# A change to a kernel

A Trainium2 kernel in raw Bass. Each change is traced through the code before it is run; then its result is given, and at the end why.

## The inputs

From the reference program:

~~~python
D_MODEL = 1024
BATCH = 1
SEQ = 256
DEPTH = 2
GRID_W = 64
CTX_LEN = 256
N_MIXERS = 2
HEAD_DIM = 64
DA_HEADS = D_MODEL // (2 * HEAD_DIM)
NA_HEADS = D_MODEL // HEAD_DIM
NA_WIN_ROWS = 8
NA_WIN_COLS = 16
D_FF = ((8 * D_MODEL + 3 * 256 - 1) // (3 * 256)) * 256
ROPE_THETA = 10000.0
Q_BLOCK = 128
EPS = 1e-6
DEPTH_2 = 1
D_CONV = D_MODEL
CONV_WIDTH = 3
MLA_HEADS = 8
QK_NOPE = 128
QK_ROPE = 64
V_HEAD = 128
Q_LORA = 256
KV_LORA = 128
MEM_LEN = 256
MEM_HEADS = 4
MEM_HEAD_DIM = D_MODEL // MEM_HEADS
N_EXPERTS = 16
EXPERT_FF = 1024
CAPACITY_FACTOR = 2
IN_COLS = 3 * D_CONV + Q_LORA + KV_LORA + QK_ROPE + 2 * D_MODEL
_drawn_inputs = setup_inputs
def setup_inputs(seed=0):
    out = dict(first_inputs(seed))
    for name, value in second_inputs(seed + 1).items():
        if name != "x":
            out[name + "_2"] = value
    return out
def setup_inputs(seed=0):
    import zlib
    import numpy as np
    out = dict(_drawn_inputs(seed))
    spreads = {}
    factors = {'norm_mix': 2.88,
     'da_lambda_q1': 4.303,
     'da_lambda_k1': 8.0,
     'da_subln': 3.575,
     'na_rpb': 8.0,
     'norm_mix_g_2': 2.962,
     'conv_b_2': 5.307,
     'q_norm_g_2': 8.0,
     'kv_norm_g_2': 8.0,
     'b_gate_2': 5.979,
     'norm_mem_g_2': 8.0,
     'norm_memkv_g_2': 8.0,
     'norm_moe_g_2': 3.894,
     'norm_final_g_2': 2.828}
    for name, (base, spread) in spreads.items():
        noise = np.random.default_rng([zlib.crc32(name.encode()), seed]).standard_normal(out[name].shape)
        drawn = base * np.exp(spread * noise) if base else spread * noise
        out[name] = __import__('jax').numpy.asarray(drawn.astype(out[name].dtype))
    for name, factor in factors.items():
        out[name] = (out[name] * factor).astype(out[name].dtype)
    return out
~~~

## The kernel

This version passes the check below. Parts that the changes do not touch are left out, as marked.

~~~python
from contextlib import ExitStack
import itertools
import numpy as np
import concourse.bass as bass
from concourse import mybir
F32 = mybir.dt.float32
I32 = mybir.dt.int32
U32 = mybir.dt.uint32
ALU = mybir.AluOpType
ACT = mybir.ActivationFunctionType
AX = mybir.AxisListType
P = 128
D = 1024
KC = D // P
CTX = 256
LAT = 256
# ... lines 17 to 34 left out
UNIT = KC * P
# ... lines 36 to 39 left out
DOUBLE = 2 * UNIT
WIDE = FC // 2 * P
PLAIN, PLAIN_IN = 6, 2
# ... lines 43 to 59 left out
    def __init__(self, name, weights, units, chunks, owner, width=UNIT, share=None, halves=0, plain=0, paired=False,
                 closes=None, skip=None):
        self.name, self.weights, self.units, self.chunks, self.owner, self.width = (
            name, weights, units, chunks, owner, width)
# ... lines 64 to 81 left out
def plan():
# ... lines 83 to 108 left out
    unit = chunk = a = d = k = pairs = 0
    for s in stages:
        s.u0, s.c0, s.a0, s.d0, s.k0 = unit, chunk, a, d, k
# ... lines 112 to 129 left out
        self.eng, self.sem, self.n = eng, sem, 0
# ... lines 131 to 134 left out
def diffusion_moe_kernel(nc, t, out):
    st = plan()
    ctx = ExitStack()
    with ctx:
        def sb(name, shape, dt=F32):
            return ctx.enter_context(nc.sbuf_tensor(name, shape, dt))
        def sem(name):
            return ctx.enter_context(nc.semaphore(name))
        ring_all = sb("ring", [P, SLOTS * WIDE + UNIT])
        ring = ring_all[:, 0:SLOTS * WIDE].rearrange("p (s n) -> p s n", s=SLOTS)
# ... lines 145 to 167 left out
        ps = ctx.enter_context(nc.psum_tensor("ps", [P, 8, 512], F32))
# ... lines 169 to 205 left out
        weight_sums = {
# ... lines 207 to 276 left out
        early = [big[:, j * DOUBLE:(j + 1) * DOUBLE] for j in range(6)]
# ... lines 278 to 333 left out
        s_used = sem("unit_used")
# ... lines 335 to 366 left out
        s_ropeD = sem("rotation_used")
        s_conv = sem("conv_ready")
        s_sel = sem("first_choices")
# ... lines 370 to 375 stand in the diff
        s_pq = sem("products_of_sums")
        s_p1sb = sem("first_product_in_sbuf")
        s_up = sem("up_of_pair")
# ... lines 379 to 410 left out
        s_pair = sem("choice_of_pair")
# ... lines 412 to 442 left out
        for n, (name, src, dst, nk, T, g, inv, m) in enumerate(norms):
# ... lines 444 to 446 left out
            later = name in ("n1l", "n2l")
# ... lines 448 to 509 left out
        def pair_bank(s, m):
            return 3 * ((m + (s.name in ("qk0", "down1"))) % 2)
# ... lines 512 to 523 left out
        def order(s, m):
            return s.m0 + m - s.plain
# ... lines 526 to 536 left out
        def _(sp):
            sp.dma_start(cols[:, :], t["cols"]).then_inc(s_mem, 16)
            sp.dma_start(memT, t["memT"]).then_inc(s_mem, 16)
            def stream(src, u0, off, n, width):
                full = n // SLOTS if n > 3 * SLOTS and u0 >= SLOTS else 0
                def load(i, j):
                    s = (u0 + j) % SLOTS
                    if u0 + j >= SLOTS or not isinstance(i, int):
                        sp.wait_ge(s_used, i * SLOTS + (u0 + j - SLOTS + 1))
# ... lines 546 to 552 left out
            def early_units(a, b):
                for j in range(a, b):
                    sp.dma_start(early[j], experts["down"][4 * (j % 2) + j // 2]).then_inc(s_early, 16)
            for s in st.values():
                if s.name == "memo":
                    sp.wait_ge(s_used, st["mix"].u0 + 8)
# ... lines 559 to 577 left out
            def last_units(i, base, pair):
                for h in range(2):
                    for e in range(2):
                        n = base + 22 + e
                        if h == 0:
                            sp.wait_ge(s_used, i * 24 + (u0 + n - EXPERT_SLOTS + 1))
# ... lines 584 to 587 left out
            def pair_units(i, base, pair, parts, last=False):
                for part, name in enumerate(parts):
                    for j in range(8):
# ... lines 591 to 595 left out
                        if base + n >= EXPERT_SLOTS:
                            sp.wait_ge(s_used, i * 24 + (u0 + base + n - EXPERT_SLOTS + 1))
                        elif at == 0:
                            sp.wait_ge(s_used, st["mla"].u0 + 8)
                        elif at == 1:
                            sp.wait_ge(s_osb, JOBS["mla"][3])
                        elif 2 <= at < 8:
                            sp.wait_ge(s_used, ring_needs[at - 2][0])
                        elif at == 8:
                            sp.wait_ge(s_part, NORM["nmoe"]["n"] + 1)
                        elif at == 9:
# ... lines 607 to 609 left out
                        elif at == EXPERT_SLOTS - 1:
# ... lines 611 to 613 left out
            pair_units(0, -AHEAD, 0, ("gate", "up"))
            with sp.Fori(0, NE // 2 - 2) as i:
                pair_units(i, 16 - AHEAD, 1, ("gate", "up", "down"))
            pair_units(NE // 2 - 2, 16 - AHEAD, 1, ("gate", "up", "down"), last=True)
# ... lines 618 to 625 left out
        def _(pool):
# ... lines 627 to 639 left out
            pool.wait_ge(s_used, st["down0h"].u0)
# ... lines 641 to 648 left out
                        bass.AP(rpb_copies.tensor, (rr - r + 7) * RPB_C + 15,
                                [[table - 1, GRID_W], [RPB_R * RPB_C, HEADS], [1, GRID_W]])).then_inc(s_bias, 16)
            bias0 = COL["b_gate"][0]
            pool.dma_start(gate_row, bass.AP(t["cols"].tensor, bias0, [[1, 16], [NCOLS, P], [1, 1]]),
                           allow_slow_non_contiguous=True).then_inc(s_gcopy, 16)
            pool.wait_ge(s_gcopy, 16)
            pool.wait_ge(s_used, st["winq"].u0)
            pool.dma_start(gate_bias, bass.AP(gate_row.tensor, 0, [[0, P], [1, 16 * P]])).then_inc(s_brow, 16)
            pool.wait_ge(s_ropeD, 8)
            pool.dma_start(cst[:, CONST["cos"][0]:CONST["sin"][1]], t["rope2"]).then_inc(s_tab, 16)
            pool.wait_ge(s_osb, JOBS["mem"][3])
            pool.dma_start(own, t["own"]).then_inc(s_tab, 16)
            pool.wait_ge(s_scat, 1)
            pool.dma_start(grow, bass.AP(t["final2"].tensor, 0, [[0, P], [1, D]])).then_inc(s_grow, 16)
        @block.tensor
        def _(pe):
# ... lines 665 to 673 left out
            def bank_free(s, i, c, per=0):
# ... lines 675 to 678 left out
                elif s.owner == "AD":
                    base, sm = (s.a0, s_freeA) if c % 2 == 0 else (s.d0, s_freeD)
                    pe.wait_ge(sm, i * (per // 2) + (base + c // 2 - 2 + 1))
                elif s.owner == "A":
# ... lines 683 to 687 left out
            def computed(s, c, mm):
                if s.raises(c)[0] == "used":
                    mm.then_inc(s_used, s.share[1])
                else:
                    mm.then_inc(s_chunk, 1)
            def rows(s, rhs, T, nk=KC, per_chunk=1, ready=None, between=None, straight=False):
                kper = nk // per_chunk
                rest = s.units % SLOTS if s.units > 3 * SLOTS and not straight else s.units
                if rest < 4 and between and s.units > rest:
                    rest += SLOTS
                def unit(i, j):
                    c, part = j // per_chunk, j % per_chunk
                    landed(s.u0, i, j)
                    if part == 0:
                        bank_free(s, i, c, SLOTS // per_chunk)
                    for k in range(kper):
                        kk = part * kper + k
                        if ready and j < per_chunk:
                            pe.wait_ge(ready[0], ready[1] + kk)
                        mm = pe.matmul(ps[:, bank(s, c), 0:T], ring[:, slot(s.u0, j), k * P:(k + 1) * P], rhs(kk),
                                       start=kk == 0, stop=kk == nk - 1)
                    mm.then_inc(s_used, 1)
# ... lines 710 to 719 left out
            def seven(s, ready=None, between=None, lead=True):
                T1, T2, T3, T4 = token_sums[s.name]
                def product(m, dst, weights, tokens, first=True, last=True):
                    for k in range(4):
                        mm = pe.matmul(dst, weights[:, k * P:(k + 1) * P], tokens(k), start=first and k == 0,
                                       stop=last and k == 3)
                    return mm
                def parts(m):
                    b = pair_bank(s, m)
                    gate, up = ring[:, slot(s.u0, 2 * m), 0:UNIT], ring[:, slot(s.u0, 2 * m + 1), 0:UNIT]
                    return gate, up, ps[:, b, 0:LAT], ps[:, b + 1, 0:LAT], ps[:, b + 1, LAT:TOK], ps[:, b + 2, 0:LAT], \
                        ps[:, b + 2, LAT:TOK]
                def first(m):
                    gate, up, p1, p6, p7, p4, p5 = parts(m)
                    landed(s.u0, 0, 2 * m)
                    if m >= 2:
                        pe.wait_ge(s_freeA, s.a0 + m - 1)
                    elif s.plain:
                        pe.wait_ge(s_freeD, s.d0)
                    else:
                        pe.wait_ge(s_freeA, s.a0)
                    for k in range(4):
                        if m == 0 and ready:
                            pe.wait_ge(ready[0], ready[1] + k)
                        mm = pe.matmul(p1, gate[:, k * P:(k + 1) * P], xn[:, k, 0:CTX], start=k == 0, stop=False,
                                       skip_group_check=True)
                    mm.then_inc(s_p1, 1)
                def second(m):
                    gate, up, p1, p6, p7, p4, p5 = parts(m)
                    pe.wait_ge(s_p1sb, order(s, m) + 1)
                    for k in range(4, KC):
                        if m == 0 and ready:
                            pe.wait_ge(ready[0], ready[1] + k)
                        mm = pe.matmul(p1, gate[:, k * P:(k + 1) * P], xn[:, k, 0:CTX], start=False, stop=k == KC - 1,
                                       skip_group_check=True)
                    mm.then_inc(s_p2, 1)
                def others(m):
                    gate, up, p1, p6, p7, p4, p5 = parts(m)
                    S1, S2, S4 = weight_sums[s.name][m % 2]
                    landed(s.u0, 0, 2 * m + 1)
                    if m == s.plain:
                        pe.wait_ge(s_tsum, 2 * list(token_sums).index(s.name) + 1)
                    pe.wait_ge(s_wsum, order(s, m) + 1)
# ... lines 763 to 765 left out
                    if m == s.plain:
                        pe.wait_ge(s_tsum, 2 * list(token_sums).index(s.name) + 2)
                    product(m, p7, up[:, 0:512], lambda k: T3[:, k, :]).then_inc(s_pq, 1)
# ... lines 769 to 774 left out
                    mm.then_inc(s_pq, 1)
                def last(m):
                    gate, up, p1, p6, p7, p4, p5 = parts(m)
                    S1, S2, S4 = weight_sums[s.name][m % 2]
                    pe.wait_ge(s_up, order(s, m) + 1)
                    for k in range(4):
                        mm = pe.matmul(p5, S4[:, k * P:(k + 1) * P], xn[:, 4 + k, lat], start=False, stop=k == 3,
                                       skip_group_check=True)
                    mm.then_inc(s_used, 2)
# ... lines 784 to 793 left out
                if s.plain:
                    early, late = slice(0, CTX), lat
# ... lines 796 to 802 left out
                    plain(1, 1, late).then_inc(s_used, 2)
# ... lines 804 to 817 left out
            def seven_narrow(s, tokens, ready, clear, between=None):
                T1, T2, T3, T4 = token_sums[s.name]
                early, later = slice(0, P), slice(P, LAT)
                tsums = 2 * list(token_sums).index(s.name)
                def product(dst, weights, moving, first=True, last=True):
                    for k in range(4):
                        mm = pe.matmul(dst, weights[:, k * P:(k + 1) * P], moving(k), start=first and k == 0,
                                       stop=last and k == 3, skip_group_check=not (first and last))
                    return mm
                def parts(m):
                    b = pair_bank(s, m)
                    gate, up = ring[:, slot(s.u0, 2 * m), 0:UNIT], ring[:, slot(s.u0, 2 * m + 1), 0:UNIT]
                    return gate, up, ps[:, b, 0:P], ps[:, b + 1, 0:P], ps[:, b + 1, P:LAT], ps[:, b + 2, 0:P], \
                        ps[:, b + 2, P:LAT]
                def first(m):
                    gate, up, p1, p6, p7, p4, p5 = parts(m)
                    landed(s.u0, 0, 2 * m)
                    if m >= 2:
                        pe.wait_ge(s_freeA, s.a0 + m - 1)
                    else:
                        pe.wait_ge(s_freeD, clear[m])
                    for k in range(4):
                        if m == 0:
                            pe.wait_ge(ready[0], ready[1] + k)
                        mm = pe.matmul(p1, gate[:, k * P:(k + 1) * P], tokens[:, k, early], start=k == 0, stop=False,
                                       skip_group_check=True)
                    mm.then_inc(s_p1, 1)
                def second(m):
                    gate, up, p1, p6, p7, p4, p5 = parts(m)
                    pe.wait_ge(s_p1sb, order(s, m) + 1)
                    for k in range(4, KC):
                        if m == 0:
                            pe.wait_ge(ready[0], ready[1] + k)
                        mm = pe.matmul(p1, gate[:, k * P:(k + 1) * P], tokens[:, k, early], start=False,
                                       stop=k == KC - 1, skip_group_check=True)
                    mm.then_inc(s_p2, 1)
                def others(m):
                    gate, up, p1, p6, p7, p4, p5 = parts(m)
                    S1, S2, S4 = weight_sums[s.name][m % 2]
                    landed(s.u0, 0, 2 * m + 1)
                    pe.wait_ge(s_wsum, order(s, m) + 1)
                    if m == 0:
                        pe.wait_ge(s_freeD, s.d0)
                        pe.wait_ge(s_tsum, tsums + 1)
                    product(p6, S2, lambda k: T2[:, k // 2, k % 2, :])
                    if m == 0:
                        pe.wait_ge(s_tsum, tsums + 2)
                    product(p7, up[:, 0:512], lambda k: T3[:, k // 2, k % 2, :]).then_inc(s_pq, 1)
                    if m >= 2:
                        pe.wait_ge(*later_done(s, m - 2))
                    product(p4, up[:, 512:UNIT], lambda k: T4[:, k // 2, k % 2, :])
                    product(p5, S1, lambda k: T1[:, k // 2, k % 2, :], first=False, last=False).then_inc(s_pq, 1)
                def last(m):
                    gate, up, p1, p6, p7, p4, p5 = parts(m)
                    S4 = weight_sums[s.name][m % 2][2]
                    pe.wait_ge(s_up, order(s, m) + 1)
                    product(p5, S4, lambda k: tokens[:, 4 + k, later], first=False).then_inc(s_used, 2)
# ... lines 875 to 887 left out
            def seven_down(s, between):
                def tokens_of(half, sl):
                    return lambda k: hid[:, 11 * half + k, sl]
                early, late = slice(0, CTX), lat
                def product(dst, weights, tokens, first=True, last=True):
                    for k in range(11):
                        mm = pe.matmul(dst, weights(k), tokens(k), start=first and k == 0, stop=last and k == 10,
                                       skip_group_check=not (first and last))
                    return mm
                def unit(m, j):
                    return lambda k: ring[:, slot(s.u0, 4 * m + j), k * P:(k + 1) * P]
                def sums(name):
                    return lambda k: down_sum(name, k)
                def first(m):
                    b = pair_bank(s, m)
                    landed(s.u0, 0, 4 * m)
                    if m < 2:
                        pe.wait_ge(s_freeA, s.a0 - 1 + m)
                        pe.wait_ge(s_freeD, s.d0 - 1 + m)
                    else:
                        pe.wait_ge(*later_done(s, m - 2))
                    product(ps[:, b, 0:LAT], unit(m, 0), tokens_of(0, early), last=False).then_inc(s_p1, 1)
                def second(m):
                    b = pair_bank(s, m)
                    landed(s.u0, 0, 4 * m + 1)
                    if m == 0:
                        pe.wait_ge(s_freeD, s.d0)
                    pe.wait_ge(s_p1sb, order(s, m) + 1)
                    product(ps[:, b, 0:LAT], unit(m, 1), tokens_of(1, early), first=False).then_inc(s_p2, 1)
# ... lines 917 to 919 left out
                def others(m):
                    b = pair_bank(s, m)
                    pe.wait_ge(s_wsum, order(s, m) + 1)
                    product(ps[:, b + 1, 0:LAT], sums("S2"), sums("T2"))
                    product(ps[:, b + 1, LAT:TOK], unit(m, 2), sums("T3")).then_inc(s_pq, 1)
                    product(ps[:, b + 2, LAT:TOK], sums("S1"), sums("T1"), first=False, last=False).then_inc(s_pq, 1)
                    if m == 0:
                        second(1)
                    pe.wait_ge(s_up, order(s, m) + 1)
                    product(ps[:, b + 2, LAT:TOK], sums("S4"), tokens_of(1, late), first=False).then_inc(s_used, 4)
# ... lines 930 to 933 left out
                second(0)
                between(1)
                for m in range(3):
                    if m == 0:
                        pe.wait_ge(s_tsum, tsums + 1)
                    fourth(m)
                    if m == 0:
                        pe.wait_ge(s_tsum, tsums + 2)
                    elif m == 1:
                        first(2)
                    else:
                        second(2)
                    others(m)
            def narrow_down(s, before):
                T1, T2, T3, T4 = token_sums[s.name]
                early, later = slice(0, P), slice(P, LAT)
                tsums = 2 * list(token_sums).index(s.name)
                def product(dst, weights, moving, first=True, last=True):
                    for k in range(11):
                        mm = pe.matmul(dst, weights(k), moving(k), start=first and k == 0, stop=last and k == 10,
                                       skip_group_check=not (first and last))
                    return mm
                def tokens_of(half, sl):
                    return lambda k: hid[:, 11 * half + k, sl]
                def unit(m, j):
                    return lambda k: ring[:, slot(s.u0, 4 * m + j), k * P:(k + 1) * P]
                def sums(v):
                    return lambda k: v[:, k, :]
                def first(m):
                    landed(s.u0, 0, 4 * m)
                    if m < 2:
                        pe.wait_ge(s_freeA, before.a1 - 1 + m)
                        pe.wait_ge(s_freeD, before.d1 - 1 + m)
                    else:
                        pe.wait_ge(*later_done(s, m - 2))
                    product(ps[:, pair_bank(s, m), 0:P], unit(m, 0), tokens_of(0, early), last=False).then_inc(s_p1, 1)
# ... lines 970 to 1007 stand in the diff
                    pe.wait_ge(s_mrows, n)
                for c in range(2):
                    for j in range(4):
# ... lines 1011 to 1027 left out
            def tokens(s, lhs, order, after=None, inside=None):
                seen = -1
                for c, (g, q) in enumerate(order):
# ... lines 1031 to 1044 left out
            def norm_sums(name):
# ... lines 1046 to 1048 left out
                for k in range(nk):
                    o = 32 * (k % 4)
                    pe.wait_ge(s_sqL if N["later"] else s_sqA, N["s0"] + k + 1)
# ... lines 1052 to 1084 left out
            def first_heads(s):
# ... lines 1086 to 1106 left out
                for c in range(4):
                    part(c, range(4, KC)).then_inc(s_used, 1)
            def halved(s, rhs, nk, between):
                n = s.halves
                parts = s.units // n
                for j in range(2 * n):
                    c = j % n
                    bank_free(s, 0, j)
                    for part in range(parts):
# ... lines 1116 to 1120 left out
                        if j >= n:
                            mm.then_inc(s_used, 1)
# ... lines 1123 to 1126 left out
            def attention(name):
# ... lines 1128 to 1148 left out
                def values(j):
                    J = jobs[j]
# ... lines 1151 to 1242 left out
            def groups_of_columns(first, last, between=None):
# ... lines 1244 to 1271 left out
                def sums(G):
                    low, high, x, p1, p6, p7, p4, p5 = parts(G)
                    name = groups[G][0]
                    T1, T2, T3, T4 = tile_sums[name]
                    S1, S2, S4 = group_weight_sums[G % 2]
# ... lines 1277 to 1292 left out
                def last_product_of(G):
                    low, high, x, p1, p6, p7, p4, p5 = parts(G)
                    S4 = group_weight_sums[G % 2][2]
                    pe.wait_ge(s_gup, G + 1)
                    for k in range(4):
                        mm = pe.matmul(p5, x(4 + k, 1), S4[:, k], start=False, stop=k == 3, skip_group_check=True)
                        if k == 0:
                            mm.then_inc(s_used, 2)
                        elif k == 2:
                            mm.then_inc(s_used, 2)
# ... lines 1303 to 1329 left out
            pe.wait_ge(s_freeA, st["win"].a1)
            rows(st["winr"], lambda k: x2n[:, k, :], LAT)
            pe.wait_ge(s_freeD, st["win"].d1)
# ... lines 1333 to 1360 left out
            pe.transpose(ps[:, 6, 0:P], ident, ident).then_inc(s_used, 1)
# ... lines 1362 to 1458 left out
            def product(i, base, part, lhs, ahead=False):
                for kk in range(4):
# ... lines 1461 to 1475 left out
                    for a in range(2):
                        k = 2 * kk + a
                        for e in range(2):
# ... lines 1479 to 1482 left out
                            if a and not ahead and base + 8 * part + 2 * kk + e >= 0:
                                mm.then_inc(s_used, 1)
# ... lines 1485 to 1565 left out
        def _(act):
# ... lines 1567 to 1688 left out
            def pair_out(j):
                J = jobs[j]
# ... lines 1691 to 1694 left out
            def turned(j):
                J = jobs[j]
# ... lines 1697 to 1778 left out
            for k in range(6):
                if k == 2:
                    act.wait_ge(*later_done(st["down0"], 0))
                    first_half(st["down0"], 2)
                    act.wait_ge(s_pq, 2 * order(st["down0"], 2) + 1)
# ... lines 1784 to 1808 left out
            for m in range(st["down1"].chunks // 2):
                if m >= 2:
                    act.wait_ge(*later_done(st["down1"], m - 2))
# ... lines 1812 to 1829 left out
            for m in range(s.chunks // 2):
# ... lines 1831 to 1833 left out
                act.wait_ge(s_p2, order(s, m) + 1)
                act.activation(u[:, PLAIN_IN + 2 * m, 0:P], ps[:, pair_bank(s, m), 0:P], ACT.Copy).then_inc(s_freeA, 1)
# ... lines 1836 to 1850 left out
            for g in range(2):
                for later in (1, 0):
                    act.wait_ge(s_zt, 2 * g + 2 - later)
# ... lines 1854 to 1879 left out
            def pair_steps(i, pair, base, last=False):
                act.wait_ge(s_used, i * 24 + (base + 8))
# ... lines 1882 to 1888 left out
                else:
                    act.wait_ge(s_used, i * 24 + (base + 24))
# ... lines 1891 to 1913 left out
        def _(dve):
# ... lines 1915 to 1997 left out
            def mod_products(a, b):
                for n in range(a, b):
                    half, k = n // 8, n % 8
                    sums = mod_sums(half // 2, half % 2)
# ... lines 2002 to 2029 left out
            def gated_half(s, j, l, part):
                chunk_ready(dve, s, 0, j)
                c, later = KC - s.halves + j % s.halves, j // s.halves
# ... lines 2033 to 2051 left out
            def sum_tokens(s, shifted):
                T1, T2, T3, T4 = token_sums[s.name]
                b11, b12, b21, b22 = xn[:, 0:4, 0:CTX], xn[:, 0:4, lat], xn[:, 4:8, 0:CTX], xn[:, 4:8, lat]
# ... lines 2055 to 2058 left out
                dve.tensor_tensor(T4, b21, T2, ALU.subtract).then_inc(s_tsum, 1)
                if s.plain:
                    dve.wait_ge(s_used, s.u0 + 2)
                dve.tensor_tensor(T3, b22, b12, ALU.subtract).then_inc(s_tsum, 1)
            def sum_weights(s, m, beside=None):
                S1, S2, S4 = weight_sums[s.name][m % 2]
                units = []
                for n in (2 * m, 2 * m + 1):
                    dve.wait_ge(s_land[(s.u0 + n) % SLOTS], 16 * ((s.u0 + n) // SLOTS + 1))
                    units.append(ring[:, (s.u0 + n) % SLOTS, 0:UNIT])
                gate, up = units
                if m >= 2:
                    dve.wait_ge(s_used, s.u0 + 2 * (m - 1))
                link(dve.tensor_tensor(S1, up[:, 0:512], up[:, 512:UNIT], ALU.add))
                link(dve.tensor_tensor(S2, S1, gate[:, 0:512], ALU.subtract))
                if beside:
                    beside()
                dve.tensor_tensor(up[:, 0:512], gate[:, 0:512], up[:, 0:512], ALU.subtract)
                dve.tensor_tensor(S4, gate[:, 512:UNIT], S2, ALU.subtract).then_inc(s_wsum, 1)
            def pair_halves(s, m, scale=None):
# ... lines 2079 to 2083 left out
                dve.wait_ge(s_p1sb, order(s, m) + 1)
                dve.wait_ge(s_pq, 2 * (order(s, m)) + 1)
# ... lines 2086 to 2089 left out
                dve.wait_ge(s_pq, 2 * (order(s, m)) + 2)
                return plus, ps[:, b + 2, :], half
            def pair_sums(s, c0, n, mods):
                for m in range(s.chunks // 2):
                    scale = pair_scale(s, m)
                    plus, p, half = pair_halves(s, m, scale if scale < 1 else None)
                    up = qk[:, c0 + 2 * m + 1, :].rearrange("p (a t) -> p a t", a=2)
# ... lines 2097 to 2100 left out
                    dve.wait_ge(s_used, s.u0 + 2 * (m + 1))
# ... lines 2102 to 2104 left out
            def pair_products(s, beside):
# ... lines 2106 to 2108 left out
                for m in range(1, FC):
                    mods = 0 if m in (4, 13) else 1
                    plus, p, half = pair_halves(s, m)
                    up = hid[:, m, :].rearrange("p (a t) -> p a t", a=2)
# ... lines 2113 to 2118 left out
                    dve.wait_ge(s_used, s.u0 + 2 * (m + 1))
# ... lines 2120 to 2123 left out
                    dve.wait_ge(s_up, order(s, m) + 1)
                    dve.tensor_tensor(hid[:, m, :], hid[:, m, :], silu_out[:, m % 2, :], ALU.mult).then_inc(s_freeD, 1)
            def down_products(s):
                b11, b12, b21, b22 = (hid[:, 11 * i:11 * i + 11, sl] for i in (0, 1) for sl in (slice(0, CTX), lat))
                T1, T2, T3, T4 = (down_sums[n][0][1]
                              for n in ("T1", "T2", "T3", "T4"))
                def weights(m):
                    units = []
                    for n in range(4 * m, 4 * m + 4):
                        dve.wait_ge(s_land[(s.u0 + n) % SLOTS], 16 * ((s.u0 + n) // SLOTS + 1))
                        units.append(ring[:, (s.u0 + n) % SLOTS, :].rearrange("p (k c) -> p k c", k=11))
                    a11, a12, a21, a22 = units
# ... lines 2136 to 2140 left out
                    link(parts("S1", lambda k: a21[:, k], lambda k: a22[:, k], ALU.add))
                    S1 = down_sums["S1"][0][1]
                    link(parts("S2", lambda k: S1[:, k], lambda k: a11[:, k], ALU.subtract))
                    dve.tensor_tensor(a21, a11, a21, ALU.subtract)
                    (s4, (k4, s4b)), (s2, (k2, s2b)) = [(v[0][1], v[1]) for v in (down_sums["S4"], down_sums["S2"])]
                    dve.tensor_tensor(s4, a12[:, 0:k4], s2[:, 0:k4], ALU.subtract)
                    dve.tensor_tensor(s4b[:, 0:k2 - k4], a12[:, k4:k2], s2[:, k4:k2], ALU.subtract)
                    dve.tensor_tensor(s4b[:, k2 - k4:11 - k4], a12[:, k2:11], s2b, ALU.subtract).then_inc(s_wsum, 1)
                def gated(c, later, src):
                    return dve.scalar_tensor_tensor(halves[:, later, c, :], src, mod[:, 0, 40 + c, later:later + 1],
                                                    halves[:, later, c, :], ALU.mult, ALU.add)
                dve.wait_ge(s_freeD, s.d0)
                dve.wait_ge(s_used, s.u0)
                link(dve.tensor_tensor(T1, b12, b11, ALU.subtract))
                link(dve.tensor_tensor(T2, b22, T1, ALU.subtract))
                dve.tensor_tensor(T4, b21, T2, ALU.subtract).then_inc(s_tsum, 1)
                dve.wait_ge(s_mred, len(MOD_GROUPS))
                dve.tensor_tensor(T3, b22, b12, ALU.subtract).then_inc(s_tsum, 1)
                weights(0)
                summed = tail[:, 0:TOK]
                for m in range(3):
                    b, half = pair_bank(s, m), second_sum[:, m % 2, :]
                    dve.wait_ge(s_p1sb, order(s, m) + 1)
                    dve.wait_ge(s_pq, 2 * order(s, m) + 1)
                    link(dve.tensor_tensor(half, ps[:, b + 1, 0:LAT], half, ALU.add))
                    link(dve.tensor_tensor(third_sum, ps[:, b + 1, LAT:TOK], half, ALU.add))
                    dve.wait_ge(s_pq, 2 * order(s, m) + 2)
# ... lines 2168 to 2170 left out
                    dve.wait_ge(s_up, order(s, m) + 1)
                    gated(2 * m + 1, 0, summed[:, 0:CTX])
                    gated(2 * m + 1, 1, summed[:, CTX:TOK])
                    dve.wait_ge(s_p2, order(s, m) + 1)
                    gated(2 * m, 0, ps[:, b, 0:LAT])
                    if m == 0:
                        mod_finish(5)
                    dve.wait_ge(s_used, s.u0 + 4 * (m + 1))
                    link(dve.tensor_tensor(half, ps[:, b + 2, LAT:TOK], half, ALU.add))
# ... lines 2180 to 2197 stand in the diff
                                      for sl in (slice(0, P), slice(P, LAT)))
                T1, T2, T3, T4 = token_sums[s.name]
# ... lines 2200 to 2208 stand in the diff
                                                    ALU.mult, ALU.add)
                for m in range(s.chunks // 2):
                    b, (half, third) = pair_bank(s, m), narrow_parts(s, m)
                    dve.wait_ge(s_p1sb, order(s, m) + 1)
# ... lines 2213 to 2218 stand in the diff
                                      third.unsqueeze(1).to_broadcast([P, 2, P]), ALU.add).then_inc(s_up, 1)
                    dve.wait_ge(s_up, order(s, m) + 1)
# ... lines 2221 to 2227 stand in the diff
                    for k in (2 * m, 2 * m + 1):
# ... lines 2229 to 2235 stand in the diff
                                  ALU.mult).then_inc(s_freeD, 1)
            def moved_product(s, m):
                up = moved[2 + m % 2]
                dve.wait_ge(s_silu, m + 1)
                dve.wait_ge(s_freeD, s.d0 + 2 * m + 2)
                dve.scalar_tensor_tensor(hid[:, m, 0:LAT], up[:, 0:LAT], up[:, LAT:LAT + 1], silu_out[:, m % 2, 0:LAT],
                                         ALU.add, ALU.mult).then_inc(s_hid, 1)
            def sum_narrow_tokens(s, X, ready):
                T1, T2, T3, T4 = token_sums[s.name]
                b11, b12, b21, b22 = [X[:, 4 * h:4 * h + 4, q * P:(q + 1) * P].rearrange("p (a b) n -> p a b n", a=2)
                                      for h in range(2) for q in range(2)]
                dve.wait_ge(ready[0], ready[1] + 3)
                link(dve.tensor_tensor(T1, b12, b11, ALU.subtract))
                dve.wait_ge(ready[0], ready[1] + 7)
# ... lines 2250 to 2256 stand in the diff
                link(dve.tensor_tensor(half, ps[:, b + 1, 0:P], half, ALU.add))
                link(dve.tensor_tensor(third, ps[:, b + 1, P:LAT], half, ALU.add))
                dve.wait_ge(s_pq, 2 * order(s, m) + 2)
# ... lines 2260 to 2265 stand in the diff
            def narrow_products(s):
                for m in range(s.chunks // 2):
                    at = hid[:, PLAIN // 2 + m, 0:LAT]
                    narrow_halves(s, m, at)
                    def product():
                        dve.wait_ge(s_gsilu, FC + m)
                        dve.wait_ge(s_up, order(s, m) + 1)
                        dve.tensor_tensor(at, at, silu_out[:, m % 2, 0:LAT], ALU.mult).then_inc(s_freeD, 1)
                    if m + 2 < s.chunks // 2:
                        sum_weights(s, m + 2, product)
# ... lines 2276 to 2282 stand in the diff
                    n = x.shape[1]
                    a, b = ropet[:, 2 * (c % 2), 0:n, :], ropet[:, 2 * (c % 2) + 1, 0:n, :]
                    rot = ps[:, rope_bank(c), 0:n * LAT].rearrange("p (n t) -> p n t", n=n)
# ... lines 2286 to 2296 left out
            def normalise(j):
# ... lines 2298 to 2302 left out
                if J["da"]:
                    sums = J["sums"]
                    link(dve.reciprocal(r[:, 1:2], asum[:, 2 * bf + 1:2 * bf + 2]))
                    link(dve.scalar_tensor_tensor(r[:, 0:1], sums, neg_lam, r[:, 1:2], ALU.mult, ALU.mult))
# ... lines 2307 to 2311 left out
            def outs(j):
                J = jobs[j]
# ... lines 2314 to 2320 left out
            def attention(name, beside=None):
# ... lines 2322 to 2417 left out
            sum_weights(st["k1"], 0)
            sum_weights(st["k1"], 1)
# ... lines 2420 to 2426 left out
            sum_weights(st["gu1"], 0)
# ... lines 2428 to 2441 left out
            moved_product(st["gu1p"], 2)
            sum_weights(st["gu1"], 1)
            narrow_products(st["gu1"])
# ... lines 2445 to 2450 stand in the diff
            newton(var[:, 0:4], rs[:, 0:4], tmp[:, 0:4])
            diagonal(rs[:, 0:4], 4)
            bc = spread_row(4)
# ... lines 2454 to 2459 left out
            def tile_sums_of(name):
                X, T = group_tokens[name], tile_sums[name]
                T1, T2, T3, T4 = T
                b11, b12, b21, b22 = [X[:, 4 * h:4 * h + 4, q * P:(q + 1) * P].rearrange("p (a b) n -> p a b n", a=2)
                                      for h in range(2) for q in range(2)]
                link(dve.tensor_tensor(T1, b12, b11, ALU.subtract))
                link(dve.tensor_tensor(T2, b22, T1, ALU.subtract))
                dve.tensor_tensor(T4, b21, T2, ALU.subtract)
                dve.tensor_tensor(T3, b22, b12, ALU.subtract).then_inc(s_gt, 1)
            def sums_of_group(G, parts=(0, 1, 2, 3)):
                name, g = groups[G]
                S1, S2, S4 = group_weight_sums[G % 2]
# ... lines 2472 to 2479 left out
                if 0 in parts:
                    link(dve.tensor_tensor(S1, high, high2, ALU.add))
                if 1 in parts:
                    link(dve.tensor_tensor(S2, S1, low, ALU.subtract))
                if 2 in parts:
                    dve.tensor_tensor(high, low, high, ALU.subtract)
                if 3 in parts:
                    dve.tensor_tensor(S4, low2, S2, ALU.subtract).then_inc(s_gw, 1)
            def group_rows(G, following=False):
                name, g = groups[G]
                b, half = 3 * (G % 2), second_sum[:, G % 2, :]
                first, second = slice(512 * g, 512 * g + 256), slice(512 * g + 256, 512 * g + 512)
# ... lines 2492 to 2512 left out
                place(0, second, rows2[:, 0, :])
                ins = place(1, second, rows2[:, 1, :])
# ... lines 2515 to 2521 left out
            scaled_rows(st["winq"], 24, 0, 3)
            for k in range(KC):
                dve.tensor_tensor(x2n[:, k, :], x2[:, k, :], bc[:, LAT:2 * LAT], ALU.mult).then_inc(s_normed, 1)
            scaled_rows(st["winp"], 0, 0, 1)
# ... lines 2526 to 2543 stand in the diff
                    scale("nq", spread_row(2))
                elif m == 6:
                    rstd("nkv", 2)
# ... lines 2547 to 2552 stand in the diff
            sums_of_group(1)
            dve.wait_ge(s_brow, 16)
            group_rows(0)
# ... lines 2556 to 2646 left out
            def pair_steps(i, pair, base, last=False):
                dve.wait_ge(s_sg, i + (pair + 1))
                dve.wait_ge(s_used, i * 24 + (base + 16))
# ... lines 2650 to 2655 left out
                dve.tensor_copy(pair_choice.unsqueeze(1), choice[:, bass.ds(i + pair, 1), :]).then_inc(s_pair, 1)
                dve.wait_ge(s_pair, i + (pair + 1))
# ... lines 2658 to 2791 left out
~~~

## The check

Each version is built for the chip and then run in the instruction-level simulator with its race detector on. The run must end, and the outputs must be finite and agree with the reference within bounds. A version can fail by a data race, a semaphore race, a deadlock, NaN or inf, wrong values, a read of memory that it has not written, or a refusal by the build. The simulator fills memory that was never written with NaN and refuses most reads of bytes that still belong to an earlier tile.

## Change 1, to the kernel above

~~~diff
--- before.py
+++ after.py
@@ -370,6 +370,8 @@
         s_rmax = sem("router_max")
         s_rexp = sem("router_exp")
         s_wsum = sem("weight_sums")
+        s_three = sem("three_of_four_wide_weight_sums")
+        s_pair = sem("wide_pair_products_done")
         s_tsum = sem("token_sums")
         s_p1 = sem("first_product")
         s_p2 = sem("second_product_added")
@@ -970,38 +972,47 @@
                 def second(m):
                     landed(s.u0, 0, 4 * m + 1)
                     pe.wait_ge(s_p1sb, order(s, m) + 1)
-                    product(ps[:, pair_bank(s, m), 0:P], unit(m, 1), tokens_of(1, early),
-                            first=False).then_inc(s_p2, 1)
+                    return product(ps[:, pair_bank(s, m), 0:P], unit(m, 1), tokens_of(1, early), first=False)
                 def others(m):
                     b = pair_bank(s, m)
                     S1, S2, S4 = weight_sums[s.name][m % 2]
                     for j in (2, 3):
                         landed(s.u0, 0, 4 * m + j)
-                    pe.wait_ge(s_wsum, order(s, m) + 1)
+                    pe.wait_ge(s_three, m + 1)
                     if m == 0:
                         pe.wait_ge(s_tsum, tsums + 1)
-                    product(ps[:, b + 1, 0:P], sums(S2), sums(T2))
+                    mm = product(ps[:, b + 1, 0:P], sums(S2), sums(T2))
+                    if m == 2:
+                        mm = second(m)
+                    mm.then_inc(s_used, 2 if m < 3 else 1)
+                    product(ps[:, b + 1, P:LAT], unit(m, 2), sums(T3)).then_inc(s_pq, 1)
                     if m == 0:
                         pe.wait_ge(s_tsum, tsums + 2)
-                    product(ps[:, b + 1, P:LAT], unit(m, 2), sums(T3)).then_inc(s_pq, 1)
-                    product(ps[:, b + 2, 0:P], unit(m, 3), sums(T4))
+                    mm = product(ps[:, b + 2, 0:P], unit(m, 3), sums(T4))
+                    if m < 3:
+                        mm.then_inc(s_used, 2)
                     product(ps[:, b + 2, P:LAT], sums(S1), sums(T1), first=False, last=False).then_inc(s_pq, 1)
                 def last(m):
                     S4 = weight_sums[s.name][m % 2][2]
+                    pe.wait_ge(s_wsum, order(s, m) + 1)
                     pe.wait_ge(s_up, order(s, m) + 1)
                     product(ps[:, pair_bank(s, m) + 2, P:LAT], sums(S4), tokens_of(1, later),
-                            first=False).then_inc(s_used, 4)
+                            first=False).then_inc(s_pair, 1)
                 first(0)
                 first(1)
-                second(0)
-                second(1)
-                for m in range(s.chunks // 2):
-                    if m >= 2:
-                        first(m)
-                    others(m)
-                    if m >= 2:
-                        second(m)
-                    last(m)
+                second(0).then_inc(s_p2, 1)
+                others(0)
+                second(1).then_inc(s_p2, 1)
+                last(0)
+                others(1)
+                first(2)
+                last(1)
+                others(2)
+                first(3)
+                last(2)
+                others(3)
+                second(3).then_inc(s_used, 3)
+                last(3)
             def mod_rows(n):
                 pe.wait_ge(s_mused, 32 * (n + 1))
                 if n:
@@ -2180,18 +2191,28 @@
                     gated(2 * m, 1, half).then_inc(s_freeD, 2)
                     if m < 2:
                         weights(m + 1)
-            def sum_wide_weights(s, m, beside=None):
-                S1, S2, S4 = weight_sums[s.name][m % 2]
+            def wide_units(s, m):
                 units = []
                 for n in range(4 * m, 4 * m + 4):
                     dve.wait_ge(s_land[(s.u0 + n) % SLOTS], 16 * ((s.u0 + n) // SLOTS + 1))
                     units.append(ring[:, (s.u0 + n) % SLOTS, :].rearrange("p (k c) -> p k c", k=11))
-                a11, a12, a21, a22 = units
+                return units
+            def first_wide_sum(s, m):
+                S1 = weight_sums[s.name][m % 2][0]
+                a11, a12, a21, a22 = wide_units(s, m)
                 if m >= 2:
-                    dve.wait_ge(s_used, s.u0 + 4 * (m - 1))
+                    dve.wait_ge(s_pair, m - 1)
                 link(dve.tensor_tensor(S1, a21, a22, ALU.add))
+            def second_wide_sum(s, m):
+                S1, S2, S4 = weight_sums[s.name][m % 2]
+                a11, a12, a21, a22 = wide_units(s, m)
                 link(dve.tensor_tensor(S2, S1, a11, ALU.subtract))
-                dve.tensor_tensor(a21, a11, a21, ALU.subtract)
+            def third_wide_sum(s, m):
+                a11, a12, a21, a22 = wide_units(s, m)
+                dve.tensor_tensor(a21, a11, a21, ALU.subtract).then_inc(s_three, 1)
+            def last_wide_sum(s, m):
+                S1, S2, S4 = weight_sums[s.name][m % 2]
+                a11, a12, a21, a22 = wide_units(s, m)
                 dve.tensor_tensor(S4, a12, S2, ALU.subtract).then_inc(s_wsum, 1)
             def narrow_down_sums(s, before):
                 b11, b12, b21, b22 = (hid[:, 11 * i:11 * i + 11, sl] for i in (0, 1)
@@ -2200,9 +2221,13 @@
                 dve.wait_ge(s_freeD, before.d1)
                 link(dve.tensor_tensor(T1, b12, b11, ALU.subtract))
                 link(dve.tensor_tensor(T2, b22, T1, ALU.subtract))
+                second_wide_sum(s, 0)
+                third_wide_sum(s, 0)
+                dve.tensor_tensor(T3, b22, b12, ALU.subtract).then_inc(s_tsum, 1)
                 dve.tensor_tensor(T4, b21, T2, ALU.subtract).then_inc(s_tsum, 1)
-                dve.tensor_tensor(T3, b22, b12, ALU.subtract).then_inc(s_tsum, 1)
-                sum_wide_weights(s, 1)
+                last_wide_sum(s, 0)
+                first_wide_sum(s, 1)
+                second_wide_sum(s, 1)
                 summed = tail[:, 0:LAT]
                 def gated(c, tokens, src):
                     return dve.scalar_tensor_tensor(h2[:, c, tokens], src, mod[:, 1, 40 + c, 1:2], h2[:, c, tokens],
@@ -2213,6 +2238,8 @@
                     dve.wait_ge(s_pq, 2 * order(s, m) + 1)
                     link(dve.tensor_tensor(half, ps[:, b + 1, 0:P], half, ALU.add))
                     link(dve.tensor_tensor(third, ps[:, b + 1, P:LAT], half, ALU.add))
+                    if m == 0:
+                        third_wide_sum(s, 1)
                     dve.wait_ge(s_pq, 2 * order(s, m) + 2)
                     dve.tensor_tensor(summed.rearrange("p (a t) -> p a t", a=2),
                                       ps[:, b + 2, 0:LAT].rearrange("p (a t) -> p a t", a=2),
@@ -2221,7 +2248,9 @@
                     link(gated(2 * m + 1, slice(0, LAT), summed))
                     dve.wait_ge(s_p2, order(s, m) + 1)
                     gated(2 * m, slice(0, P), ps[:, b, 0:P])
-                    dve.wait_ge(s_used, s.u0 + 4 * (m + 1))
+                    if m == 0:
+                        last_wide_sum(s, 1)
+                    dve.wait_ge(s_pair, m + 1)
                     link(dve.tensor_tensor(half, ps[:, b + 2, P:LAT], half, ALU.add))
                     gated(2 * m, slice(P, LAT), half).then_inc(s_freeD, 2)
                     dve.wait_ge(s_freeD, s.d0 + 2 * m + 2)
@@ -2229,7 +2258,10 @@
                         dve.tensor_scalar(x2[:, k, :], h2[:, k, :], small[:, 128 + k:129 + k], None,
                                           ALU.mult).then_inc(s_nD, 1)
                     if m + 2 < s.chunks // 2:
-                        sum_wide_weights(s, m + 2)
+                        first_wide_sum(s, m + 2)
+                        second_wide_sum(s, m + 2)
+                        third_wide_sum(s, m + 2)
+                        last_wide_sum(s, m + 2)
             def moved_chunk(s, c):
                 chunk_ready(dve, s, 0, c)
                 dve.tensor_tensor(moved[2 * (c % 2) + c // 2 % 2], ps[:, (s.c0 + c) % 4, 0:LAT + 1], row,
@@ -2250,7 +2282,7 @@
                 link(dve.tensor_tensor(T2, b22, T1, ALU.subtract))
                 dve.tensor_tensor(T4, b21, T2, ALU.subtract).then_inc(s_tsum, 1)
                 dve.tensor_tensor(T3, b22, b12, ALU.subtract).then_inc(s_tsum, 1)
-            def narrow_halves(s, m, up, later=None):
+            def narrow_halves(s, m, up, later=None, beside=None):
                 b, (half, third) = pair_bank(s, m), narrow_parts(s, m)
                 dve.wait_ge(s_p1sb, order(s, m) + 1)
                 dve.wait_ge(s_pq, 2 * order(s, m) + 1)
@@ -2260,6 +2292,8 @@
                 dve.tensor_tensor(up.rearrange("p (a t) -> p a t", a=2),
                                   ps[:, b + 2, 0:LAT].rearrange("p (a t) -> p a t", a=2),
                                   third.unsqueeze(1).to_broadcast([P, 2, P]), ALU.add).then_inc(s_up, 1)
+                if beside:
+                    beside(m)
                 dve.wait_ge(s_used, s.u0 + 2 * (m + 1))
                 dve.tensor_tensor(half if later is None else later, ps[:, b + 2, P:LAT], half,
                                   ALU.add).then_inc(s_late if later is None else s_freeD, 1)
@@ -2276,7 +2310,7 @@
                     else:
                         product()
                     if m + 2 == s.chunks // 2:
-                        sum_wide_weights(st["down1"], 0)
+                        first_wide_sum(st["down1"], 0)
             def rope(first, xs, cos, sin):
                 for c, x in enumerate(xs, first):
                     dve.wait_ge(s_rope, c + 1)
@@ -2445,6 +2479,7 @@
             link(dve.tensor_tensor(small[:, 128:136], col("final", 0, 8), col("mix2", 0, 8), ALU.mult))
             narrow_down_sums(st["down1"], st["gu1"])
             sum_weights(st["win"], 0)
+            sum_weights(st["win"], 1)
             dve.wait_ge(s_stat, NORM["nfm"]["n"] + 1)
             link(dve.tensor_scalar(var[:, 0:2], ps[:, 4, 0:2], EPS, None, ALU.add))
             link(dve.scalar_tensor_tensor(var[:, 2:4], var[:, 0:2], EPS, ps[:, 4, 2:4], ALU.mult, ALU.add))
@@ -2526,18 +2561,13 @@
             sum_narrow_tokens(st["win"], x2n, (s_normed, 1))
             scaled_rows(st["winp"], 0, 1, 2)
             s = st["win"]
-            sum_weights(s, 1)
-            for m in range(s.chunks // 2):
-                c = PLAIN_IN + 2 * m
-                narrow_halves(s, m, u[:, c + 1, :], u[:, c, P:LAT])
+            def small_steps(m):
                 if m < 2:
                     for k in range(4 * m, 4 * m + 4):
                         ins = dve.scalar_tensor_tensor(h2[:, k, :], h2[:, k, :], col("final", k), bc[:, 0:LAT],
                                                        ALU.mult, ALU.mult)
                     link(ins)
-                if m + 2 < s.chunks // 2:
-                    sum_weights(s, m + 2)
-                if m == 2:
+                elif m == 2:
                     rstd("nq", 2)
                     diagonal(rs[:, 0:2], 2)
                 elif m == 4:
@@ -2547,6 +2577,11 @@
                     diagonal(rs[:, 0:2], 2)
                 elif m == 8:
                     scale("nkv", spread_row(2))
+            for m in range(s.chunks // 2):
+                c = PLAIN_IN + 2 * m
+                narrow_halves(s, m, u[:, c + 1, :], u[:, c, P:LAT], small_steps)
+                if m + 2 < s.chunks // 2:
+                    sum_weights(s, m + 2)
             sums_of_group(0)
             chunk_ready(dve, st["winr"], 0, 0)
             dve.tensor_copy(u[:, 43, :], ps[:, st["winr"].c0 % 4, 0:LAT]).then_inc(s_freeD, 1)
~~~

### Trace

1. Hunks in order.
 - Semaphores: `s_three` and `s_pair` are added ahead of `s_wsum`.
 - PE `narrow_down`: `second` returns its matmul without incrementing. `others` waits on `s_three` and raises `s_used` in pieces. `last` waits on `s_wsum` and raises `s_pair`. The call order is unrolled.
 - DVE: `sum_wide_weights` is split into four parts, touching ring units 4m..4m+3 and S1, S2, S4.
 - `narrow_down_sums`: T3 and T4 swap order, the sums are interleaved, and the `s_used` waits become `s_pair` waits.
 - `narrow_halves` gains `beside`; `narrow_products` calls only `first_wide_sum`.
 - The main body moves `sum_weights(st["win"], 1)` earlier and passes the small steps as `small_steps`.

2. `s_used` total for down1. With four pairs, m = 0 and 1 give 2 + 2. For m = 2, `mm = second(m)` carries 2 and the T4 product carries 2. For m = 3, the first increment is 1 and `second(3).then_inc(s_used, 3)` gives 3. That is four per pair and 16 in all, as before, so the counts of later stages are kept.

3. What each early `s_used` releases. Does every reader of the released slot precede the increment?
 - In pair 0 the units are a11 = u0, a12 = u0+1, a21 = u0+2, a22 = u0+3.
 - PE runs `first(0)` (a11), `second(0)` (a12), then `others(0)`. It waits `s_three` >= 1 and `tsums + 1`, runs S2·T2, and does `mm.then_inc(s_used, 2 if m < 3 else 1)`. `s_used` is then u0+2, which declares a11 and a12 finished.
 - DVE order for pair 0 is S2, `a21 = a11 - a21` with `s_three`, T3 with `s_tsum`, T4 with `s_tsum`, and only then `last_wide_sum(s, 0)`: `dve.tensor_tensor(S4, a12, S2, ALU.subtract).then_inc(s_wsum, 1)`.
 - So DVE reads a12 after both events PE waited for. `s_wsum` is waited on by PE in `last(0)`, after the release.

4. Does the loader act on that release alone? Its printed wait is `sp.wait_ge(s_used, i * SLOTS + (u0 + j - SLOTS + 1))`. For the unit SLOTS places after u0+1, the threshold is u0+2, exactly the value reached in step 3. Nothing in that wait mentions `s_wsum`. The DMA that rewrites the slot of a12 is therefore unordered with DVE's read of a12. Lines 546 to 552 are left out, but the wait printed is the slot's release.

5. Timing of that pair of accesses. After T3, DVE still has T4 and S4 to do, each over 11·128 = 1408 fp32 elements. The Trainium skill gives fp32 `tensor_tensor` as (N+151)/0.96 ns, about 1.6 µs, so the S4 read ends about 3.2 µs after T3. S2·T2 is 11 short matmuls and can finish well before that, with first bytes from HWDGE about 0.6 µs after issue. The overlap may be real, not only formal.

6. Middle trip, m = 1. `third_wide_sum(s, 1)` sits in the m = 0 body, and `last_wide_sum(s, 1)` comes later, after the `s_p2` wait. PE `others(1)` needs `s_three` >= 2 and raises `s_used` to u0+6, releasing unit u0+5, which is a12 of pair 1. DVE's read of it again follows. Pair 2 has the same shape: `s_three` comes from the third sum and a12 is read by the fourth. Pair 3 releases one unit first and unit u0+13 only at `second(3)`, still without `s_wsum`.

7. `s_p2`. Which matmuls raise it now? Only `second(0).then_inc(s_p2, 1)` and `second(1).then_inc(s_p2, 1)`. The results for m = 2 and m = 3 raise `s_used` instead. DVE keeps `dve.wait_ge(s_p2, order(s, m) + 1)` for every m. At m = 2 it needs m0−plain+3 and has m0−plain+2. The next producer is win's `second`, behind PE `last(3)`, which waits on `s_up` for m = 3; DVE raises that only after leaving m = 2. PE and DVE wait on each other, so a hang follows if the run gets that far.

8. `s_pair` by name. The new binding at line 374 is followed by the old `s_pair = sem("choice_of_pair")`, which stands after lines 379 to 410. Closures run later and see the last binding, so PE's four increments go to the expert choice semaphore. Within narrow_down the counts still start at 0 and work. In `pair_steps`, `dve.wait_ge(s_pair, i + (pair + 1))` would find 4 already present, so it no longer guards the `pair_choice` copy just issued. That is a further data race, but far later.

9. Buffer reuse. S1 and S2 of pair m+2 wait `s_pair` >= m−1 in the new numbering, and `last(m)` is the final reader of S4 and follows the S1 and S2 products. For m = 2 the threshold 1 is `last(0)`. This closes.

10. T sums. T3 now raises `s_tsum` first, but T2 is linked earlier on the same queue, and T4's product waits `tsums + 2`. PE's T3 product waits on `tsums + 1`, raised by T3 itself. This closes.

11. `small_steps` and `sum_weights(st["win"], 1)`. The beside call sits between `s_up` and the `s_used` wait, and PE's `last` needs only `s_up`, so no cycle appears in the printed lines. The buffers behind `weight_sums["win"]` are defined in lines left out and decide nothing here.

12. Ranking. The a12 slot is released without DVE's S4 read from the first wide pair on, before the missing `s_p2` increment stops DVE at the third. The reused `s_pair` name comes later still. With the race detector on, the forecast is a data race between the ring load and the S4 subtraction. The hang is the close second, and it is certain if the race is not reported first.

Verdict before the run: it fails with a data race (chance of passing: 2 in 100).

### Result

The version failed with a data race.

~~~text
RaceCondition: Single-core race (core 0)
WRITE(ring) without proper synchronization with prior op READ(ring) which is DVE instruction #1239, but this WRITE is only synchronized with DVE instructions through #1237. The current op is SDMA packets on HWDGE queue of SP (qSPDynamicHW) engines 0,1,2,3,4,5,6,7,8,9,10,11,12,13,14,15 (#199 on engine 0).
Prior Instruction I-11443 : DVE TensorTensor wait:S[unit_landed_3]>=384 out=[dt.float32@aux_set:[[12288, 128], [1, 1408]]] in=[dt.float32@ring_set+1408:[[12288, 128], [1, 1408]], dt.float32@work_set+1408:[[5120, 128], [1, 1408]]] op=AluOpType.subtract  update:S[weight_sums]++1
Current Instruction I-469 :  SP DMACopy wait:S[unit_used]>=186 out=[dt.float32@ring_set+1408:[[12288, 128], [1, 1408]]] in=[dt.float32@in_down1_set+1622016:[[1408, 128], [1, 1408]]] queue=qSPDynamicHW mode=Copy oob_is_err=True cce_op=AluOpType.bypass single_packet=False ant_dge_precooked=True  update:S[unit_landed_1]+=16
~~~

## Trying a fix

Steps 3 and 4 found this fault. The message's SDMA write, which waits `unit_used` >= 186, refills a12 at `ring_set+1408` while DVE #1239, the S4 subtraction that raises `weight_sums`, reads it; only #1237 is ordered. Steps 7 and 8 name two further slips, mended too.

~~~diff
--- before.py
+++ after.py
@@ -372,5 +372,5 @@
         s_wsum = sem("weight_sums")
         s_three = sem("three_of_four_wide_weight_sums")
-        s_pair = sem("wide_pair_products_done")
+        s_wide_done = sem("wide_pair_products_done")
         s_tsum = sem("token_sums")
         s_p1 = sem("first_product")
@@ -982,14 +982,12 @@
                     if m == 0:
                         pe.wait_ge(s_tsum, tsums + 1)
-                    mm = product(ps[:, b + 1, 0:P], sums(S2), sums(T2))
-                    if m == 2:
-                        mm = second(m)
-                    mm.then_inc(s_used, 2 if m < 3 else 1)
+                    product(ps[:, b + 1, 0:P], sums(S2), sums(T2)).then_inc(s_used, 1)
                     product(ps[:, b + 1, P:LAT], unit(m, 2), sums(T3)).then_inc(s_pq, 1)
+                    if m >= 2:
+                        second(m).then_inc(s_p2, 1)
                     if m == 0:
                         pe.wait_ge(s_tsum, tsums + 2)
-                    mm = product(ps[:, b + 2, 0:P], unit(m, 3), sums(T4))
-                    if m < 3:
-                        mm.then_inc(s_used, 2)
+                    pe.wait_ge(s_wsum, order(s, m) + 1)
+                    product(ps[:, b + 2, 0:P], unit(m, 3), sums(T4)).then_inc(s_used, 3)
                     product(ps[:, b + 2, P:LAT], sums(S1), sums(T1), first=False, last=False).then_inc(s_pq, 1)
                 def last(m):
@@ -998,5 +996,5 @@
                     pe.wait_ge(s_up, order(s, m) + 1)
                     product(ps[:, pair_bank(s, m) + 2, P:LAT], sums(S4), tokens_of(1, later),
-                            first=False).then_inc(s_pair, 1)
+                            first=False).then_inc(s_wide_done, 1)
                 first(0)
                 first(1)
@@ -1012,5 +1010,4 @@
                 last(2)
                 others(3)
-                second(3).then_inc(s_used, 3)
                 last(3)
             def mod_rows(n):
@@ -2202,5 +2199,5 @@
                 a11, a12, a21, a22 = wide_units(s, m)
                 if m >= 2:
-                    dve.wait_ge(s_pair, m - 1)
+                    dve.wait_ge(s_wide_done, m - 1)
                 link(dve.tensor_tensor(S1, a21, a22, ALU.add))
             def second_wide_sum(s, m):
@@ -2251,5 +2248,5 @@
                     if m == 0:
                         last_wide_sum(s, 1)
-                    dve.wait_ge(s_pair, m + 1)
+                    dve.wait_ge(s_wide_done, m + 1)
                     link(dve.tensor_tensor(half, ps[:, b + 2, P:LAT], half, ALU.add))
                     gated(2 * m, slice(P, LAT), half).then_inc(s_freeD, 2)
~~~

Each pair now frees a11 after `s_three` and the other three units after `s_wsum`, 1 + 3 = 4, so 16 in all. `s_p2` is raised four times and `pair_steps` has its own semaphore again. The added waits close no visible cycle: every fourth sum needs only products issued earlier. The main risk is `small_steps`, now ahead of `sum_weights(s, m + 2)`, whose statistics rest on left-out lines; ACT's left-out waits are a smaller one. Chance of passing: 66 in 100.

The patched version failed with a data race.

~~~text
RaceCondition: Single-core race (core 0)
READ(aux) without proper synchronization with prior op WRITE(aux) that updates gate_bias_rows_loaded to 16, but this READ only waited on gate_bias_rows_loaded >= 0. The prior op is SDMA packets on SWDGE queue 0 (qPoolDynamic) engines 0,1,2,3,4,5,6,7,8,9,10,11,12,13,14,15 (#116 on engine 0).
Prior Instruction I-1138 :  PL DMACopy wait:S[unit_used]>=200 out=[dt.float32@aux_set+5120:[[12288, 128], [1, 2048]]] in=[dt.float32@gate_row_set:[[0, 128], [1, 2048]]] queue=qPoolDynamic mode=Copy oob_is_err=True cce_op=AluOpType.bypass single_packet=False ant_dge_precooked=False  update:S[gate_bias_rows_loaded]+=16
[cut]
~~~

### A second try, on top of the first

The ring race is gone; the first patch fell short. It kept a total that ends too early. The first message puts unit u0+1's release at 186, so u0 is 184 and 16 increments end at 200. The Pool DMA waits `unit_used` >= 200, `st["winq"].u0`, and writes 2048 elements at `aux_set+5120`. The first message shows down1's S4 in `aux` too. The reader is cut; likely it is pair 3's product with S1 or S4. Before the change `last(3)` raised the final counts; the change moved all 16 ahead of it, and the patch kept that in `others(3)`, before both products. The repair can hold one count until `last(3)` has read S4. That product already raises `s_wide_done`, so at m = 3 it raises `s_used`, and DVE waits on that, as before the change.

~~~diff
--- before.py
+++ after.py
@@ -989,5 +989,5 @@
                         pe.wait_ge(s_tsum, tsums + 2)
                     pe.wait_ge(s_wsum, order(s, m) + 1)
-                    product(ps[:, b + 2, 0:P], unit(m, 3), sums(T4)).then_inc(s_used, 3)
+                    product(ps[:, b + 2, 0:P], unit(m, 3), sums(T4)).then_inc(s_used, 3 if m < 3 else 2)
                     product(ps[:, b + 2, P:LAT], sums(S1), sums(T1), first=False, last=False).then_inc(s_pq, 1)
                 def last(m):
@@ -996,5 +996,5 @@
                     pe.wait_ge(s_up, order(s, m) + 1)
                     product(ps[:, pair_bank(s, m) + 2, P:LAT], sums(S4), tokens_of(1, later),
-                            first=False).then_inc(s_wide_done, 1)
+                            first=False).then_inc(s_wide_done if m < 3 else s_used, 1)
                 first(0)
                 first(1)
@@ -2248,5 +2248,8 @@
                     if m == 0:
                         last_wide_sum(s, 1)
-                    dve.wait_ge(s_wide_done, m + 1)
+                    if m < 3:
+                        dve.wait_ge(s_wide_done, m + 1)
+                    else:
+                        dve.wait_ge(s_used, s.u0 + 4 * (m + 1))
                     link(dve.tensor_tensor(half, ps[:, b + 2, P:LAT], half, ALU.add))
                     gated(2 * m, slice(P, LAT), half).then_inc(s_freeD, 2)
~~~

Pair 3 counts 1 + 2 + 1 = 4, so `unit_used` reaches 200 only when PE has finished every read of the down1 sums, and the Pool DMA follows them. `s_wide_done` ends at 3; the sums ask for at most 2 and the loop for at most 3. `last(3)` needs no load gated on 200 in the printed lines. Left are a reader other than the likely one, and `small_steps` ahead of later weight sums, where a hang could still show. Chance of passing: 72 in 100.

The patched version passed the check.

The run confirms both races gone in the simulator; the patched version was not run on a chip. Holding one count until `last(3)` cures the second. The reader, called likely, was a guess at left-out lines, which the pass supports but does not name. Given up: a12's early release, and the T4 product's freedom from `s_wsum`. No run tested the `s_p2` increments or the rename to `s_wide_done` alone.

## Why change 1 failed

A slot's release must follow every reader, DVE's included; code and message show it. In the original kernel the `s_wsum` wait preceded every product of `others`, and the release came at `last`. A count that another queue takes as leave to overwrite a stage's scratch must also follow that stage's last read of the bytes it overwrites.

A chip would be exposed to wrong data too: the engines synchronise only through semaphores, per the Trainium skill, and no semaphore orders this load after the read.

The trace in hindsight. Step 3 decided it, with step 4's threshold.

Step 2 holds as a sum but missed that the total came before `last(3)`, while the printed `pool.wait_ge(s_used, st["winq"].u0)` takes it as the end of down1. The second run exposed that.

Step 6 is false where "Pair 2 has the same shape" counts pair 2 as exposed. Its words on pair 3, "still without `s_wsum`", hold, but they show no exposure. DVE finishes pair 2's S4 before it raises `s_up` for pair 1, and PE's `last(1)` waits for that `s_up` before `others(2)`. Pair 3 is closed the same way by `last(2)`. Only pairs 0 and 1 are exposed.

Steps 7 and 8 are sound on the printed lines, but no run showed either fault; the reader of `pair_choice` that step 8's race needs stands on left-out lines. The patched version has neither fault. Step 11 left the win buffers open on left-out lines; the pass shows no fault there. Step 1 misplaces the new semaphores: the diff adds them after `s_wsum`, ahead of `s_tsum`. Step 9 slips an index: the sums of pair m wait for `s_pair` >= m−1, so those of pair m+2 wait for m+1; its conclusion stands.

To carry over. When a change raises a slot's "used" semaphore earlier, or splits sums so that one engine signals before its last read, list every reader of each unit released, on every engine, and find the wait that puts it before the increment. Then list every other wait on that count, and check what each takes it to have finished, scratch buffers included.
